# A change to a kernel

A Trainium2 kernel in raw Bass. Each change is traced through the code before it is run; then its result is given, and at the end why.

## The inputs

From the reference program:

~~~python
D_MODEL = 1024
BATCH = 1
SEQ = 512
DEPTH = 2
N_MIXERS = 2
SSM_GROUP = 16
SSM_GROUPS = D_MODEL // SSM_GROUP
SSM_STATE = 64
CONV_WIDTH = 3
FFN_HIDDEN = ((8 * D_MODEL + 3 * 256 - 1) // (3 * 256)) * 256
N_SSM_LAYERS = (DEPTH + 1) // 2
N_CONV_LAYERS = DEPTH // 2
RMS_EPS = 1e-6
DT_MIN = 1e-3
DT_MAX = 1e-1
N_ATTN_LAYERS = (DEPTH + 1) // 2
N_HGRN_LAYERS = DEPTH // 2
ATTN_HEAD_DIM = 64
ATTN_HEADS = D_MODEL // ATTN_HEAD_DIM
DILATED_PATTERNS = ((128, 1), (512, 4), (2048, 16))
N_GROUPS = len(DILATED_PATTERNS)
ROPE_THETA = 10000.0
HGRN_EXPAND = 128
HGRN_HEADS = D_MODEL // HGRN_EXPAND
HGRN_DK = HGRN_EXPAND
HGRN_DV = D_MODEL // HGRN_HEADS
HGRN_CHUNK = 64
D_FF = 4 * D_MODEL
LN_EPS = 1e-5
DEEPNORM_ALPHA = (2 * DEPTH) ** 0.25
DEEPNORM_BETA = (8 * DEPTH) ** -0.25
F32 = jnp.float32
_drawn_inputs = setup_inputs
def setup_inputs(seed=0):
    out = dict(first_inputs(seed))
    for name, value in second_inputs(seed + 1).items():
        if name != "x":
            out[name + "_2"] = value
    return out
def setup_inputs(seed=0):
    import zlib
    import numpy as np
    out = dict(_drawn_inputs(seed))
    spreads = {}
    factors = {'norm1_g': 4.498,
     'norm2_g': 6.319,
     'b_ada': 2.91,
     'ssm_a_re': 64.0,
     'ssm_a_im': 47.384,
     'ssm_log_step': 55.64,
     'ssm_b_re': 64.0,
     'ssm_b_im': 64.0,
     'ssm_c_re': 64.0,
     'ssm_c_im': 64.0,
     'final_g': 2.819,
     'hgrn_norm_g_2': 24.077,
     'lb_logits_2': 8.0}
    for name, (base, spread) in spreads.items():
        noise = np.random.default_rng([zlib.crc32(name.encode()), seed]).standard_normal(out[name].shape)
        drawn = base * np.exp(spread * noise) if base else spread * noise
        out[name] = __import__('jax').numpy.asarray(drawn.astype(out[name].dtype))
    for name, factor in factors.items():
        out[name] = (out[name] * factor).astype(out[name].dtype)
    return out
~~~

## The kernel

This version passes the check below. Parts that the changes do not touch are left out, as marked.

~~~python
import math
from contextlib import ExitStack
import numpy as np
from concourse import mybir
from concourse.alu_op_type import AluOpType as ALU
F32 = mybir.dt.float32
F32R = mybir.dt.float32r
BF16 = mybir.dt.bfloat16
I32 = mybir.dt.int32
ACT = mybir.ActivationFunctionType
AX = mybir.AxisListType
P = 128
D = 1024
T = 512
KT = D // P
HALF = 4 * 512
FFN0 = 2816
FFN1 = 4096
DFF_CHUNKS0 = (8, 8, 6)
# ... lines 20 to 23 left out
N_ADA = 24
NEG = -1.0e30
P_SSM = 0
P_FFN_A = P_SSM + 4
P_CONV = P_FFN_A + 17
P_CONVO = P_CONV + 8
P_FFN_B = P_CONVO + 2
P_ATTN = P_FFN_B + 17
P_ATTNO = P_ATTN + 24
P_FFN_C = P_ATTNO + 2
P_HGRN = P_FFN_C + 16
P_HGRNO = P_HGRN + 8
P_FFN_D = P_HGRNO + 2
N_PAIRS = P_FFN_D + 16
# ... lines 38 to 47 left out
def build(nc, debug, xT, xU, cT, adaw, bada, norms, s5a, s5bc, s5d, wstream, convw, lnp, hgn, lbl,
          rot, masks, hmask, consts, jsel, gsel, out, dbg=None):
    with ExitStack() as ctx:
# ... lines 51 to 55 left out
        X = sb("X", [P, KT, T])
        Gh = sb("Gh", [P, KT, T], F32R)
        Gl = sb("Gl", [P, KT, T], F32R)
        raw = sb("raw", [P, 2, HALF])
# ... lines 60 to 62 left out
        MODS = sb("MODS", [P, 96])
# ... lines 64 to 73 left out
        PS = ctx.enter_context(nc.psum_tensor("PS", [P, 8, 512], F32))
# ... lines 75 to 77 left out
        c_act = sb("c_act", [P, D], c=s5)
# ... lines 79 to 94 left out
        Et = sb("Et", [P, 2, 2, 9, 4, 16], c=s5)
# ... lines 96 to 100 left out
        Kf = sb("Kf", [P, 8, P], c=s5)
        u_s = sb("u_s", [P, 2, T], c=s5)
        U_s = sb("U_s", [P, 2, 8, NC_S5], c=s5)
# ... lines 104 to 115 left out
        tmp = sb("tmp", [P, 4, T])
        nv = sb("nv", [P, 3, T])
# ... lines 118 to 138 left out
        SS = sb("SS", [P, 7, P], c=hg)
# ... lines 140 to 142 left out
        adab = sb("adab", [P, 2, HALF], c=cv)
        c_act2 = sb("c_act2", [P, D], c=cv)
# ... lines 145 to 149 left out
        raw_in = [sem("raw_in0"), sem("raw_in1")]
        ada_used = sem("ada_used")
        ada2_in = [sem("ada2_in0"), sem("ada2_in1")]
        ada2_used, c2_in, c2_act = sem("ada2_used"), sem("c2_in"), sem("c2_act")
        split_h = sem("split_h")
        split_l = sem("split_l")
        acc_ready = sem("acc_ready")
        free_act = sem("free_act")
        free_dve = sem("free_dve")
# ... lines 159 to 161 left out
        nm_x = sem("nm_x")
        nm_sq = sem("nm_sq")
        nm_mm = sem("nm_mm")
        nm_xs = sem("nm_xs")
# ... lines 166 to 171 left out
        class Order:
            def __init__(self, eng, s):
                self.eng, self.s, self.n = eng, s, 0
            def step(self, ins):
                ins.then_inc(self.s, 1)
                self.n += 1
            def sync(self):
                self.eng.wait_ge(self.s, self.n)
# ... lines 180 to 182 left out
        s5_s = {n: sem("s5_" + n) for n in (
            "fir", "mods", "cact", "ab", "sel", "rn", "ru", "abu", "tab", "e", "f", "tr", "ftc", "kx", "kf", "inc",
            "xin", "inter", "yi", "y", "yv", "g", "gh", "gl", "u", "prm_a", "prm_v")}
# ... lines 186 to 195 left out
        HID = {"A": 0, "CV": 22, "B": 30, "C": 52, "D": 84}
        @block.sync
        def _(sp):
            for dst, src in ((cst[:, 0:3 * P], consts[:, :]), (c_act[:, :], cT), (S5A[:, :, :], s5a), (BC[:, :, :, :], s5bc),
                             (BM[:, :], hmask[:, 4 * P + T:4 * P + T + 64]), (NRM[:, :, :], norms),
                             (bada_s[:, :], bada[:, 0:48]), (S5D[:, :], s5d), (GS[:, :, :], gsel), (JS[:, :, :], jsel)):
                sp.dma_start(dst, src).then_inc(consts_in, 16)
            sp.dma_start(X[:, :, :], xT).then_inc(x_in, 16)
            for a in range(2):
                sp.dma_start(raw[:, a, :], adaw[a]).then_inc(raw_in[a], 16)
            sp.dma_start(XU[:, :, :], xU).then_inc(xu_in, 16)
            for a in range(2, N_ADA):
                sp.wait_ge(ada_used, a - 1)
                sp.dma_start(raw[:, a % 2, :], adaw[a]).then_inc(raw_in[a % 2], 16)
            for dst, src in ((LNP[:, :, :], lnp), (CW[:, :, :], convw), (HG[:, :], hgn), (LB[:, 0:2, :], lbl), (bada2[:, :], bada[:, 48:96])):
                sp.dma_start(dst, src).then_inc(late_in, 16)
            def load(p, widths, first=False):
                for h in range(2):
                    if first:
                        sp.wait_ge(ada_used, N_ADA - 1 + h)
                    else:
                        sp.wait_ge(split_l, 2 * p - 1 + h)
                    sp.dma_start(raw[:, h, 0:widths[h]], wstream[p][:, h * HALF:h * HALF + widths[h]]).then_inc(raw_in[h], 16)
# ... lines 219 to 253 stand in the diff
                    mm(PS[:, bank + 1, :], ones_d, nv[:, 0, :], start=True, stop=True).then_inc(nm_mean, 1)
            pe.wait_ge(consts_in, 160)
            norm_sums(0, 7, None)
# ... lines 257 to 298 left out
            for t in range(KT):
# ... lines 300 to 313 left out
                for g in range(8):
                    e, i = g // 4, g % 4
                    r = slice(64 * e, 64 * e + 64)
                    for c in range(2):
                        last = mm(PS[0:64, 5 + g // 4, (g % 4) * P:(g % 4) * P + P], Xin[r, c, i, 0:NC_S5],
                                  Et[r, b, c, 1:9, i, :], start=c == 0, stop=c == 1)
# ... lines 320 to 326 left out
            def wait_pair(p):
                pe.wait_ge(split_l, 2 * p + 2)
# ... lines 329 to 335 stand in the diff
                    if ready is not None and m == 0:
                        ready(k)
                    c0 = (k // 4) * HALF + (k % 4) * w + m * P
                    o = PS[:, 4 * s + m, :]
                    mm(o, Wh[:, s, c0:c0 + P], xl[:, k, :], start=k == 0, stop=False)
                    mm(o, Wl[:, s, c0:c0 + P], xh[:, k, :], start=False, stop=False)
                    last = mm(o, Wh[:, s, c0:c0 + P], xh[:, k, :], start=False, stop=k == kt - 1)
                    if k == kt - 1:
                        last.then_inc(acc_ready, 1 if m < nt - 1 else 5 - nt)
                if by_k:
                    for k in range(kt):
                        for m in range(nt):
                            one(k, m)
                else:
# ... lines 350 to 355 stand in the diff
                return lambda k: pe.wait_ge(hid_l, first + k + 1)
            def swiglu(p0, n, name):
                h0 = HID[name]
                p, done = p0, 0
                for ci, tiles in enumerate(DFF_CHUNKS0):
                    for j in range(tiles // 2):
                        first = ci == 0 and j == 0
# ... lines 363 to 372 stand in the diff
                        p = p0 + 4 * ci + j
# ... lines 374 to 398 stand in the diff
            for un in range(8):
                p = P_ATTN + 3 * un
                product(p, p % 2, KT, 4, Hh, Hl, by_k=un == 0, ready=after_norm(4) if un == 0 else None)
                product(p + 1, (p + 1) % 2, KT, 2, Hh, Hl)
# ... lines 403 to 414 left out
                pe.wait_ge(free_act, p2 + 1)
                pe.wait_ge(free_dve, p2 + 1)
# ... lines 417 to 441 left out
                for g in range(8):
# ... lines 443 to 450 left out
                    for j in range(6):
                        last = nc.tensor.transpose(PS[:, 4 + j // 4, (j % 4) * P:(j % 4) * P + P], Pr[:, j * P:(j + 1) * P], ident)
# ... lines 453 to 463 stand in the diff
                product(p, 0, KT, 4, Hh, Hl, by_k=un == 0, ready=after_norm(6) if un == 0 else None)
                wait_pair(p + 1)
# ... lines 466 to 475 left out
                for h in range(2):
# ... lines 477 to 484 left out
                    last.then_inc(hg_s["kt"], 1)
# ... lines 486 to 499 left out
                                          start=False, stop=c % 2 == 1, skip_group_check=True)
                    last.then_inc(hg_s["o"], 1)
# ... lines 502 to 518 stand in the diff
            def rsqrt_estimate(n):
                act.wait_ge(nm_v, n + 1)
                o.link(A(nv[:, 1, :], nv[:, 2, :], ACT.Ln))
                A(Rn[:, :], nv[:, 1, :], ACT.Exp, scale=-0.5).then_inc(nm_r0, 1)
            def split(p, widths):
                s = p % 2
                for h in range(2):
                    act.wait_ge(raw_in[h], 16 * (N_ADA // 2 + p + 1))
                    if h == 0 and p >= 2:
                        act.wait_ge(acc_ready, 4 * (p - 1))
                    nc.scalar.copy(Wh[:, s, h * HALF:h * HALF + widths[h]], raw[:, h, 0:widths[h]]).then_inc(split_h, 1)
            def ahead(p):
# ... lines 531 to 537 stand in the diff
                    act.wait_ge(nm_t, 8 * (n - 1) + k + 1)
                    if shift is None:
                        nc.scalar.copy(Hh[:, k, :], X[:, k, :]).then_inc(nm_h, 1)
# ... lines 541 to 543 left out
            A(c_act[:, :], c_act[:, :], ACT.Silu).then_inc(s5_s["cact"], 1)
# ... lines 545 to 558 left out
            for t in range(KT):
# ... lines 560 to 570 left out
                nc.scalar.copy(Gh[:, t, :], yg[:, :]).then_inc(s5_s["gh"], 1)
            act.wait_ge(s5_s["gl"], KT)
            act.wait_ge(s5_s["y"], KT)
            act.wait_ge(s5_s["mods"], 1)
            split(0, half_width(0))
            for j in range(4):
                p = P_SSM + j
# ... lines 578 to 581 left out
                    act.wait_ge(acc_ready, 4 * p + 3 + m)
                    A(tmp[:, m, :], PS[:, 4 * (p % 2) + 2 + m, :], ACT.Sigmoid).then_inc(hid_t, 1)
# ... lines 584 to 591 stand in the diff
                act.sem_inc(free_act, 1)
            def up_pair(p, func, g0, nt):
                ahead(p)
                for m in range(nt):
# ... lines 596 to 600 left out
                hc[0] += nt
                act_free(hc[0])
                for m in range(nt):
                    t = hc[1] + m
                    act.wait_ge(hid_f, 8 + t + 1)
                    nc.scalar.copy(Gh[:, g0 + m, :], tmp[:, t % 4, :]).then_inc(hid_h, 1)
                hc[1] += nt
            def down_pair(p):
                ahead(p)
                act.sem_inc(free_act, 1)
            def swiglu(p0):
                p = p0
                for tiles in DFF_CHUNKS0:
                    for j in range(tiles // 2):
                        up_pair(p, ACT.Silu, 2 * j, 2)
                        p += 1
                    for _ in range(2):
                        down_pair(p)
                        p += 1
            act.wait_ge(c2_in, 16)
            A(c_act2[:, :], c_act2[:, :], ACT.Silu).then_inc(c2_act, 1)
            swiglu(P_FFN_A)
            act.wait_ge(s5_s["mods"], 2)
            norm(2, lambda k: MODS[:, 48 + k:49 + k])
            act.wait_ge(lb_diff, 1)
            o.link(A(LB[:, 3, :], LB[:, 2, :], ACT.Sigmoid, scale=-1.0))
            A(LB[:, 2, :], LB[:, 2, :], ACT.Sigmoid).then_inc(lb_done, 1)
            for j in range(8):
                p = P_CONV + j
# ... lines 630 to 637 left out
                nc.scalar.copy(Gh[:, j, :], tmp[:, 3, :]).then_inc(hid_h, 1)
                hc[1] += 1
            for j in range(2):
                down_pair(P_CONVO + j)
            norm(3, lambda k: MODS[:, 72 + k:73 + k])
# ... lines 643 to 645 left out
            for un in range(8):
                p = P_ATTN + 3 * un
                for q in range(3):
                    ahead(p + q)
                    s = (p + q) % 2
                    if q == 2:
# ... lines 652 to 654 left out
                        act.sem_inc(free_act, 1)
                        continue
                    for m in range((4, 2)[q]):
# ... lines 658 to 661 left out
                        for a in range(4):
                            ins = nc.scalar.copy(swp[32 * a:32 * a + 32, :], PS[32 * (a ^ 1):32 * (a ^ 1) + 32, 4 * s + m, :])
                        ins.then_inc(at_s["swap"], 1)
                    act.wait_ge(at_s["swap"], nsw)
                    act.sem_inc(free_act, 1)
                for g in range(8):
# ... lines 668 to 672 left out
                    A(Pr[:, :], PS[:, b:b + 2, :].rearrange("p b n -> p (b n)")[:, 0:768], ACT.Exp, bias=sm[:, 0, g % 4:g % 4 + 1],
                      scale=0.125, accum_out=sm[:, 1, g % 4:g % 4 + 1]).then_inc(at_s["p"], 1)
# ... lines 675 to 681 left out
            def sq_relu(p0):
                for ci in range(4):
                    for j in range(4):
                        p = p0 + 4 * ci + j
                        if j < 2:
                            up_pair(p, ACT.Relu, 4 * j, 4)
                        else:
                            down_pair(p)
            sq_relu(P_FFN_C)
            norm(6, lambda k: LNP[:, 3, k:k + 1])
            for un in range(4):
# ... lines 693 to 698 left out
                for h in range(2):
# ... lines 700 to 705 left out
                    if h == 1:
                        act.wait_ge(hg_s["sg"], 3 * (g + 1))
                        act.sem_inc(free_act, 2)
                    act.wait_ge(hg_s["f"], g + 1)
                    A(tmp[:, 0, :], tmp[:, 1, :], ACT.Ln).then_inc(hg_s["ln"], 1)
# ... lines 711 to 715 left out
                    act.wait_ge(hg_s["kt"], g + 1)
# ... lines 717 to 721 left out
                    o.link(A(nv[:, 1, :], nv[:, 2, :], ACT.Ln))
                    A(Rn[:, :], nv[:, 1, :], ACT.Exp, scale=-0.5).then_inc(hg_s["r0"], 1)
                    act.wait_ge(hg_s["on"], g + 1)
                    nc.scalar.copy(Gh[:, g, :], tmp[:, 0, :]).then_inc(hg_s["gh"], 1)
            for j in range(2):
# ... lines 727 to 733 stand in the diff
        def _(dve):
            o = Order(dve, v_ord)
            V_ = nc.vector
            TT, TS, STT = V_.tensor_tensor, V_.tensor_scalar, V_.scalar_tensor_tensor
            link, step, sync = o.link, o.step, o.sync
            def low(p, widths):
                s = p % 2
                for h in range(2):
                    dve.wait_ge(split_h, 2 * p + h + 1)
                    w = slice(h * HALF, h * HALF + widths[h])
                    TT(Wl[:, s, w], raw[:, h, 0:widths[h]], Wh[:, s, w].bitcast(F32), ALU.subtract).then_inc(split_l, 1)
            def ahead(p):
                if p + 1 < N_PAIRS:
                    low(p + 1, half_width(p + 1))
            def newton(r, v, a, b):
                link(TT(a, r, r, ALU.mult))
                link(STT(b, a, -0.5, v, ALU.mult, ALU.mult))
# ... lines 751 to 756 stand in the diff
                link(TS(r, x, -87.0, 88.0, ALU.max, ALU.min))
                link(TS(q, r, 1.0 / math.log(2.0), 12582912.0, ALU.mult, ALU.add))
                link(TS(n, q, -12582912.0, None, ALU.add))
                link(STT(r, n, -0.693359375, r, ALU.mult, ALU.add))
                link(STT(r, n, 2.12194440e-4, r, ALU.mult, ALU.add))
# ... lines 762 to 768 left out
            lr, dt, li = pr[0], pr[1], S5A[:, 1, :]
            link(TS(lr, S5A[:, 0, :], -1e-4, None, ALU.min))
# ... lines 771 to 776 stand in the diff
            c1, c2 = 6.28125, 2 * math.pi - 6.28125
            c2h = float(np.float32(np.round(c2 * 2 ** 20) / 2 ** 20))
            link(STT(pr[6], pr[5], -c1, pr[4], ALU.mult, ALU.add))
            link(STT(pr[6], pr[5], -c2h, pr[6], ALU.mult, ALU.add))
# ... lines 781 to 786 stand in the diff
            link(TS(cos, pr[7], -2.0, 1.0, ALU.mult, ALU.add))
            ar, ai = AP_[:, 0, :, :], AP_[:, 1, :, :]
            step(V_.memset(ar[:, 0, :], 1.0))
            step(V_.memset(ai[:, 0, :], 0.0))
            step(TT(ar[:, 1, :], pr[3], cos, ALU.mult))
            link(TT(ai[:, 1, :], pr[3], sin, ALU.mult))
            def cmul(dr, di, xr, xi, yr, yi, t0, t1):
                step(TT(t0, xr, yr, ALU.mult))
                link(TT(t1, xi, yi, ALU.mult))
                link(TT(t0, t0, t1, ALU.subtract))
                step(TT(t1, xr, yi, ALU.mult))
                link(TT(di, xi, yr, ALU.mult))
                step(TT(di, di, t1, ALU.add))
                link(V_.tensor_copy(dr, t0))
# ... lines 801 to 804 left out
            link(V_.reciprocal(pr[17], pr[17]))
# ... lines 806 to 815 left out
            for lo, n in ((1, 1), (1, 2), (1, 4)):
                cmul(ar[:, n + 1:2 * n + 1, :], ai[:, n + 1:2 * n + 1, :], ar[:, 1:n + 1, :], ai[:, 1:n + 1, :],
# ... lines 818 to 823 stand in the diff
                src = (tw[:, 0, :], tw[:, 1, :]) if i <= 3 else (PW[:, 0, i - 4, :], PW[:, 1, i - 4, :])
                dst = (tw[:, 0, :], tw[:, 1, :]) if i < 2 else (PW[:, 0, max(i - 3, 0), :], PW[:, 1, max(i - 3, 0), :])
                if i == 3:
                    continue
# ... lines 828 to 839 left out
            link(TT(pr[12], pr[12], pr[12], ALU.mult))
# ... lines 841 to 876 stand in the diff
            link(STT(AB_f[:, 0, :], MODS[:, 8:16], 1.0, NRM[:, 0, :], ALU.add, ALU.mult))
            dve.sem_inc(s5_s["ab"], 1)
            dve.wait_ge(s5_s["sel"], 1)
            step(V_.tensor_copy(AB_U[:, :, :].rearrange("p g a -> p (g a)"), PS[:, 1, 0:P]))
            dve.wait_ge(s5_s["ru"], 1)
            link(V_.tensor_copy(RU[:, :], PS[:, 2, 0:NC_S5]))
            dve.sem_inc(s5_s["abu"], 1)
            dve.wait_ge(x_in, 16)
            dve.wait_ge(xu_in, 16)
            def s5_uf(t):
# ... lines 887 to 891 left out
                link(STT(u_s[:, b, :], X[:, t, :], AB_f[:, 0, t:t + 1], Rn[:, :], ALU.mult, ALU.mult))
# ... lines 893 to 897 left out
            def s5_kf(t):
# ... lines 899 to 901 left out
                for e in range(2):
                    r = slice(64 * e, 64 * e + 64)
                    ins = TT(Kf[r, :, 64 * e:64 * e + 64], PS[r, 3, :].rearrange("p (l n) -> p l n", l=8),
# ... lines 905 to 907 left out
                dve.sem_inc(s5_s["kf"], 1)
# ... lines 909 to 911 left out
            for t in range(KT):
# ... lines 913 to 935 left out
                dve.sem_inc(s5_s["xin"], 1)
# ... lines 937 to 944 left out
                STT(yv[:, :], u_s[:, b, :], S5D[:, t:t + 1], PS[:, 7, :], ALU.mult, ALU.add).then_inc(s5_s["yv"], 1)
                dve.wait_ge(s5_s["gh"], t + 1)
                TT(Gl[:, t, :], yg[:, :], Gh[:, t, :].bitcast(F32), ALU.subtract).then_inc(s5_s["gl"], 1)
            dve.wait_ge(ada_used, N_ADA)
            link(TT(MODS[:, 16:48], MODS[:, 16:48], bada_s[:, 16:48], ALU.add))
            link(STT(AM[:, 1, :], MODS[:, 32:40], 1.0, NRM[:, 1, :], ALU.add, ALU.mult))
            dve.sem_inc(s5_s["mods"], 1)
            low(0, half_width(0))
            for j in range(4):
                p = P_SSM + j
                ahead(p)
                for m in range(2):
                    t = 2 * j + m
                    dve.wait_ge(hid_t, t + 1)
# ... lines 959 to 973 stand in the diff
                    dve.wait_ge(nm_mm, 8 * n + 8)
                    STT(nv[:, 2, :], PS[:, bank, :], eps, nv[:, 0, :], ALU.add, ALU.add).then_inc(nm_v, 1)
                else:
                    dve.wait_ge(nm_mm, 8 * n + 8)
                    TS(nv[:, 2, :], PS[:, bank, :], eps, None, ALU.add).then_inc(nm_v, 1)
                dve.wait_ge(nm_r0, n + 1)
                newton(Rn[:, :], nv[:, 2, :], nv[:, 0, :], nv[:, 1, :])
                def scaled(k):
                    if ln is not None:
                        link(TT(tmp[:, k % 4, :], X[:, k, :], mu[:, :], ALU.subtract))
                        STT(tmp[:, k % 4, :], tmp[:, k % 4, :], gain(k), Rn[:, :], ALU.mult, ALU.mult).then_inc(nm_t, 1)
                    elif bias is None:
                        STT(X[:, k, :], X[:, k, :], gain(k), Rn[:, :], ALU.mult, ALU.mult).then_inc(nm_t, 1)
                    else:
                        STT(tmp[:, k % 4, :], X[:, k, :], gain(k), Rn[:, :], ALU.mult, ALU.mult).then_inc(nm_t, 1)
                def lowp(k):
                    hh = Hh[:, k, :].bitcast(F32)
                    if ln is not None:
                        dve.wait_ge(nm_t, 8 * (n - 1) + k + 1)
                        if last:
                            TS(X[:, k, :], tmp[:, k % 4, :], bias(k), None, ALU.add).then_inc(nm_l, 1)
# ... lines 995 to 997 left out
                        TT(Hl[:, k, :], X[:, k, :], hh, ALU.subtract).then_inc(nm_l, 1)
                    elif bias is None:
                        dve.wait_ge(nm_h, 8 * (n - 1) + k + 1)
                        TT(Hl[:, k, :], X[:, k, :], hh, ALU.subtract).then_inc(nm_l, 1)
                    else:
                        dve.wait_ge(nm_h, 8 * (n - 1) + k + 1)
                        STT(Hl[:, k, :], tmp[:, k % 4, :], bias(k), hh, ALU.add, ALU.subtract).then_inc(nm_l, 1)
# ... lines 1005 to 1010 left out
            def hidden_out(t, g):
                dve.wait_ge(hid_h, t + 1)
                TT(Gl[:, g, :], tmp[:, t % 4, :], Gh[:, g, :].bitcast(F32), ALU.subtract).then_inc(hid_l, 1)
            def ada2(a):
                dve.wait_ge(ada2_in[a % 2], 16 * (a // 2 + 1))
                for m in range(2):
                    w = adab[:, a % 2, m * D:(m + 1) * D]
                    ins = STT(w, w, 1.0, c_act2[:, :], ALU.mult, ALU.mult, accum_out=MODS[:, 48 + 2 * a + m:49 + 2 * a + m])
                    if m:
                        ins.then_inc(ada2_used, 1)
                    else:
                        step(ins)
            def up_swiglu(p, g0):
# ... lines 1024 to 1030 left out
                dve.sem_inc(free_dve, 1)
                for m in range(2):
# ... lines 1033 to 1046 stand in the diff
                for tiles in DFF_CHUNKS0:
                    for j in range(tiles // 2):
                        up_swiglu(p, 2 * j)
                        if P_FFN_A <= p < P_FFN_A + 12:
                            ada2(2 * (p - P_FFN_A))
# ... lines 1052 to 1068 stand in the diff
                        ahead(p)
                        for m in range(4):
                            t = hc[1] + m
                            dve.wait_ge(hid_t, hc[0] + m + 1)
                            TT(tmp[:, t % 4, :], tmp[:, t % 4, :], tmp[:, t % 4, :], ALU.mult).then_inc(hid_f, 1)
                        dve.sem_inc(free_dve, 1)
                        for m in range(4):
                            hidden_out(hc[1] + m, 4 * j + m)
# ... lines 1077 to 1087 stand in the diff
            for n, c0 in ((2, 56), (3, 80)):
                link(STT(AM[:, n, :], MODS[:, c0:c0 + 8], 1.0, NRM[:, n, :], ALU.add, ALU.mult))
            dve.sem_inc(s5_s["mods"], 1)
            norm(2, lambda k: AM[:, 2, k:k + 1], lambda k: MODS[:, 48 + k:49 + k], RMS_EPS)
            dve.wait_ge(late_in, 16 * 5)
            TT(LB[:, 2, :], LB[:, 1, :], LB[:, 0, :], ALU.subtract).then_inc(lb_diff, 1)
            link(V_.memset(CVb[:, 0:2], 0.0))
            for j in range(8):
                p = P_CONV + j
# ... lines 1097 to 1103 left out
                link(STT(tmp[:, 3, :], CVb[:, 1:T + 1], CW[:, 1, j:j + 1], tmp[:, 3, :], ALU.mult, ALU.add))
                link(STT(tmp[:, 3, :], CVb[:, 0:T], CW[:, 0, j:j + 1], tmp[:, 3, :], ALU.mult, ALU.add))
                TT(tmp[:, 3, :], tmp[:, 3, :], PS[:, 4 * s, :], ALU.mult).then_inc(hid_f, 1)
                dve.wait_ge(hid_f, 8 + t + 1)
                dve.sem_inc(free_dve, 1)
                dve.wait_ge(hid_h, t + 1)
                TT(Gl[:, j, :], tmp[:, 3, :], Gh[:, j, :].bitcast(F32), ALU.subtract).then_inc(hid_l, 1)
# ... lines 1111 to 1120 stand in the diff
            for un in range(8):
                p = P_ATTN + 3 * un
                for q in range(3):
                    ahead(p + q)
                    s = (p + q) % 2
                    if q == 2:
                        dve.sem_inc(free_dve, 1)
                        continue
# ... lines 1129 to 1137 left out
                    dve.sem_inc(free_dve, 1)
                def head_out(h):
# ... lines 1140 to 1142 left out
                    hi = Gh[rows, un, :].rearrange("p (n r) -> p r n", r=4)
                    link(V_.tensor_copy(hi, src))
                    TT(Gl[rows, un, :].rearrange("p (n r) -> p r n", r=4), src, hi.bitcast(F32), ALU.subtract).then_inc(at_s["otl"], 1)
                for g in range(8):
# ... lines 1147 to 1150 left out
                    link(V_.reduce_max(sm[:, 0, sl], PS[:, b:b + 2, :].rearrange("p b n -> p (b n)")[:, 0:768], AX.X))
# ... lines 1152 to 1154 left out
                    dve.wait_ge(at_s["p"], tot + 1)
                    link(V_.reciprocal(sm[:, 1, sl], sm[:, 1, sl]))
# ... lines 1157 to 1166 stand in the diff
            for un in range(4):
                p = P_HGRN + 2 * un
                ahead(p)
                ahead(p + 1)
                for h in range(2):
# ... lines 1172 to 1177 left out
                    dve.wait_ge(hg_s["ln"], g + 1)
                    V_.tensor_tensor_scan(tmp[:, 1, :], RST[:, :], tmp[:, 0, :], 0.0, ALU.mult, ALU.add).then_inc(hg_s["b"], 1)
# ... lines 1180 to 1190 left out
                    if h == 1:
                        dve.sem_inc(free_dve, 2)
                    dve.sem_inc(hg_s["ke"], 1)
# ... lines 1194 to 1196 left out
                    link(V_.tensor_copy(SS[:, 0, :], PS[:, 6, 0:P]))
                    for c in range(1, 7):
                        ins = STT(SS[:, c, :], SS[:, c - 1, :], tmp[:, 2, 64 * c + 63:64 * c + 64], PS[:, 6 + c % 2, (c // 2) * P:(c // 2) * P + P],
                                  ALU.mult, ALU.add)
                        if c < 6:
                            link(ins)
                        else:
                            ins.then_inc(hg_s["st"], 1)
                    dve.wait_ge(hg_s["ms"], g + 1)
                    TS(nv[:, 2, :], PS[:, 5, :], RMS_EPS, None, ALU.add).then_inc(hg_s["v2"], 1)
                    dve.wait_ge(hg_s["r0"], g + 1)
                    newton(Rn[:, :], nv[:, 2, :], nv[:, 0, :], nv[:, 1, :])
                    STT(tmp[:, 0, :], PS[:, 4, :], HG[:, g:g + 1], Rn[:, :], ALU.mult, ALU.mult).then_inc(hg_s["on"], 1)
# ... lines 1210 to 1219 stand in the diff
            g_ = nc.gpsimd
            n = [0]
            def link(ins):
                ins.then_inc(pord, 1)
# ... lines 1224 to 1226 left out
            pool.wait_ge(s5_s["tab"], 1)
            for t in range(KT):
# ... lines 1229 to 1250 left out
                link(TTg(Et[:, b, 0], etmp[:, 0], etmp[:, 1], ALU.subtract))
                link(TTg(etmp[:, 0], coef(0), mat(1), ALU.mult))
                link(TTg(etmp[:, 1], coef(1), mat(0), ALU.mult))
# ... lines 1254 to 1259 stand in the diff
           ffn_w_up_2, ffn_w_down_2):
    f = np.float32
# ... lines 1262 to 1268 left out
    a["cT"] = np.ascontiguousarray(np.broadcast_to(np.asarray(c), (P, D)))
    a["adaw"] = np.ascontiguousarray(np.asarray(w_ada).transpose(0, 2, 1).reshape(2 * N_ADA, 2, P, D).transpose(0, 2, 1, 3).reshape(2 * N_ADA, P, HALF))
# ... lines 1271 to 1284 left out
    def add(w, tiles=None, rows=slice(None)):
        k = w.shape[0] // P
        n = w.shape[1]
        w = w.reshape(k, P, n).transpose(1, 0, 2)
        blk = np.zeros((P, 2, HALF), f)
        blk[:, 0, :4 * n] = w[:, 0:4].reshape(P, -1)
        blk[:, 1, :(k - 4) * n] = w[:, 4:].reshape(P, -1)
        pairs.append(blk.reshape(P, 2 * HALF))
# ... lines 1293 to 1295 left out
    def swiglu(wi, wd):
        h = 0
        for tiles in DFF_CHUNKS0:
            for j in range(tiles // 2):
                c0 = h + 256 * j
                add(np.concatenate([wi[:, c0:c0 + 256], wi[:, FFN0 + c0:FFN0 + c0 + 256]], 1))
            for d_ in range(2):
                add(wd[h:h + tiles * P, 512 * d_:512 * d_ + 512])
            h += tiles * P
# ... lines 1305 to 1318 left out
    def sq_relu(wu, wd):
        for ci in range(4):
            for j in range(2):
                add(wu[:, 1024 * ci + 512 * j:1024 * ci + 512 * j + 512])
            for j in range(2):
                add(wd[1024 * ci:1024 * ci + 1024, 512 * j:512 * j + 512])
# ... lines 1325 to 1386 left out
~~~

## The check

Each version is built for the chip and then run in the instruction-level simulator with its race detector on. The run must end, and the outputs must be finite and agree with the reference within bounds. A version can fail by a data race, a semaphore race, a deadlock, NaN or inf, wrong values, a read of memory that it has not written, or a refusal by the build. The simulator fills memory that was never written with NaN and refuses most reads of bytes that still belong to an earlier tile.

## Change 1, to the kernel above

~~~diff
--- before.py
+++ after.py
@@ -219,35 +219,24 @@
             load(0, half_width(0), True)
             for p in range(1, N_PAIRS):
                 if p == P_ATTN + 2:
-                    sp.wait_ge(nm_x, 4)
+                    sp.wait_ge(nm_x, 8 * 4)
                     for dst, src in ((ROT[:, :, :], rot[:, :, :]), (MK0[:, :, :], masks[:, 0:4 * 512].rearrange("p (r k) -> p r k", r=4)),
                                      (MK1[:, :], masks[:, 4 * 512:4 * 512 + 256]), (identb[:, :], masks[:, 4 * 512 + 256:4 * 512 + 384])):
                         sp.dma_start(dst, src).then_inc(late_in, 16)
                 if p == P_HGRN + 2:
-                    sp.wait_ge(nm_x, 6)
+                    sp.wait_ge(nm_x, 8 * 6)
                     for dst, src in ((HM[:, :, :], hmask[:, 0:4 * P].rearrange("p (r k) -> p r k", r=4)), (RST[:, :], hmask[:, 4 * P:4 * P + T])):
                         sp.dma_start(dst, src).then_inc(late_in, 16)
                 load(p, half_width(p))
-                if p == P_SSM + 3:
-                    sp.dma_start(c_act2[:, :], cT).then_inc(c2_in, 16)
-                if P_FFN_A <= p < P_FFN_A + 12:
-                    for a in (2 * (p - P_FFN_A), 2 * (p - P_FFN_A) + 1):
-                        if a >= 2:
-                            sp.wait_ge(ada2_used, a - 1)
-                        sp.dma_start(adab[:, a % 2, :], adaw[N_ADA + a]).then_inc(ada2_in[a % 2], 16)
             sp.wait_ge(nm_l, 8 * 8)
             sp.dma_start(out, X[:, :, :]).then_inc(out_done, 16)
-            if debug:
-                pass
             sp.wait_ge(out_done, 16)
         @block.tensor
         def _(pe):
             mm = nc.tensor.matmul
-            def norm_sums(n, bank, ln):
-                if n > 0:
-                    pass
-                for k in range(KT):
-                    pe.wait_ge(nm_sq, 8 * (n - 0) + k + 1)
+            def norm_sums(n, bank, ln, ks=None):
+                for k in range(KT) if ks is None else ks:
+                    pe.wait_ge(nm_sq, 8 * n + k + 1)
                     mm(PS[:, bank, :], ones_d, sq[:, k % 2, :], start=k == 0, stop=k == KT - 1).then_inc(nm_mm, 1)
                 if ln is not None:
                     pe.wait_ge(nm_xs, ln + 1)
@@ -329,7 +318,7 @@
                 if not isinstance(p, int) or p >= 2:
                     pe.wait_ge(free_act, p - 1)
                     pe.wait_ge(free_dve, p - 1)
-            def product(p, s, kt, nt, xh, xl, by_k=False, ready=None):
+            def product(p, s, kt, nt, xh, xl, by_k=False, ready=None, between=None):
                 wait_pair(p)
                 w = nt * P
                 def one(k, m):
@@ -350,6 +339,8 @@
                     for m in range(nt):
                         for k in range(kt):
                             one(k, m)
+                        if between is not None:
+                            between(m)
             def after_norm(n):
                 return lambda k: pe.wait_ge(nm_l, 8 * (n - 1) + k + 1)
             def after_hidden(first):
@@ -363,10 +354,13 @@
                         product(p, p % 2, KT, 4, Hh, Hl, by_k=first, ready=after_norm(n) if first else None)
                         p += 1
                     for d in range(2):
-                        product(p, p % 2, tiles, 4, Gh, Gl, by_k=d == 0, ready=after_hidden(h0 + done) if d == 0 else None)
+                        if d == 1 and ci == 2:
+                            last_product(p, n + 1, tiles, DOWN)
+                        else:
+                            product(p, p % 2, tiles, 4, Gh, Gl, by_k=d == 0, ready=after_hidden(h0 + done) if d == 0 else None)
                         p += 1
                     done += tiles
-            def sq_relu(p0, n, name):
+            def sq_relu(p0, n, name, ln):
                 h0 = HID[name]
                 for ci in range(4):
                     for j in range(4):
@@ -374,25 +368,31 @@
                         first = ci == 0 and j == 0
                         if j < 2:
                             product(p, j % 2, KT, 4, Hh, Hl, by_k=first, ready=after_norm(n) if first else None)
+                        elif j == 3 and ci == 3:
+                            last_product(p, n + 1, KT, DOWN, ln)
                         else:
                             product(p, j % 2, KT, 4, Gh, Gl, by_k=j == 2, ready=after_hidden(h0 + 8 * ci) if j == 2 else None)
-            def stats_after(p, n, ln=None):
-                pe.wait_ge(free_act, p)
-                pe.wait_ge(free_dve, p)
-                norm_sums(n, 4 * ((p + 1) % 2), ln)
-            for j in range(4):
+            def last_product(p, n, kt, done, ln=None):
+                bank = 4 * ((p + 1) % 2)
+                def sums(m):
+                    if m == 1:
+                        pe.wait_ge(free_act, p)
+                        pe.wait_ge(free_dve, p)
+                    if m in done:
+                        norm_sums(n, bank, None, done[m])
+                product(p, p % 2, kt, 4, Gh, Gl, between=sums)
+                norm_sums(n, bank, ln, range(max(max(r) for r in done.values()) + 1, KT))
+            DOWN = {1: range(0, 2), 2: range(2, 4), 3: range(4, 6)}
+            for j in range(3):
                 product(P_SSM + j, j % 2, KT, 4, Gh, Gl, by_k=j == 0,
                         ready=(lambda k: pe.wait_ge(s5_s["gl"], k + 1)) if j == 0 else None)
-            stats_after(P_FFN_A - 1, 1)
+            last_product(P_SSM + 3, 1, KT, {3: range(0, 6)})
             swiglu(P_FFN_A, 1, "A")
-            stats_after(P_CONV - 1, 2)
             for j in range(8):
                 product(P_CONV + j, (P_CONV + j) % 2, KT, 3, Hh, Hl, by_k=j == 0, ready=after_norm(2) if j == 0 else None)
-            for j in range(2):
-                product(P_CONVO + j, (P_CONVO + j) % 2, KT, 4, Gh, Gl, by_k=j == 0, ready=after_hidden(HID["CV"]) if j == 0 else None)
-            stats_after(P_FFN_B - 1, 3)
+            product(P_CONVO, P_CONVO % 2, KT, 4, Gh, Gl, by_k=True, ready=after_hidden(HID["CV"]))
+            last_product(P_CONVO + 1, 3, KT, DOWN)
             swiglu(P_FFN_B, 3, "B")
-            stats_after(P_ATTN - 1, 4)
             def tokens(x, k, r, perm):
                 return x[:, k, r * P:(r + 1) * P] if not perm else x[:, k, :].rearrange("p (n r) -> p r n", r=4)[:, r, :]
             pe.wait_ge(late_in, 16 * 9)
@@ -453,11 +453,9 @@
                     last.then_inc(at_s["pt"], 1)
                 outputs(7)
                 pe.wait_ge(at_s["otl"], 2 * (un + 1))
-            for j in range(2):
-                product(P_ATTNO + j, (P_ATTNO + j) % 2, KT, 4, Gh, Gl)
-            stats_after(P_FFN_C - 1, 5, 0)
-            sq_relu(P_FFN_C, 5, "C")
-            stats_after(P_HGRN - 1, 6, 1)
+            product(P_ATTNO, P_ATTNO % 2, KT, 4, Gh, Gl)
+            last_product(P_ATTNO + 1, 5, KT, DOWN, 0)
+            sq_relu(P_FFN_C, 5, "C", 1)
             pe.wait_ge(late_in, 16 * 11)
             for un in range(4):
                 p = P_HGRN + 2 * un
@@ -502,17 +500,17 @@
                     pe.wait_ge(hg_s["sq"], g + 1)
                     mm(PS[:, 5, :], ones_h, sq[:, 0, :], start=True, stop=True).then_inc(hg_s["ms"], 1)
                     pe.wait_ge(hg_s["gl"], g + 1)
-            for j in range(2):
-                product(P_HGRNO + j, (P_HGRNO + j) % 2, KT, 4, Gh, Gl)
-            stats_after(P_FFN_D - 1, 7, 2)
-            sq_relu(P_FFN_D, 7, "D")
-            stats_after(N_PAIRS - 1, 8, 3)
+            product(P_HGRNO, P_HGRNO % 2, KT, 4, Gh, Gl)
+            last_product(P_HGRNO + 1, 7, KT, DOWN, 2)
+            sq_relu(P_FFN_D, 7, "D", 3)
         @block.scalar
         def _(act):
             o = Order(act, a_ord)
             A = nc.scalar.activation
             def squares(n):
                 for k in range(KT):
+                    if n:
+                        act.wait_ge(nm_x, 8 * (n - 1) + k + 1)
                     if 8 * n + k >= 2:
                         act.wait_ge(nm_mm, 8 * n + k - 1)
                     A(sq[:, k % 2, :], X[:, k, :], ACT.Square).then_inc(nm_sq, 1)
@@ -531,7 +529,6 @@
                 if p + 1 < N_PAIRS:
                     split(p + 1, half_width(p + 1))
             def norm(n, shift=None):
-                act.wait_ge(nm_x, n)
                 squares(n)
                 rsqrt_estimate(n)
                 for k in range(KT):
@@ -584,8 +581,6 @@
                 act.wait_ge(hid_t, 2 * j + 2)
                 act.sem_inc(free_act, 1)
             norm(1, lambda k: MODS[:, 24 + k:25 + k])
-            def hidden(t, bank, func, g, part="swiglu"):
-                pass
             hc = [8, 0]
             def act_free(n_hid_t):
                 act.wait_ge(hid_t, n_hid_t)
@@ -727,7 +722,6 @@
                 down_pair(P_HGRNO + j)
             norm(7, lambda k: LNP[:, 5, k:k + 1])
             sq_relu(P_FFN_D)
-            act.wait_ge(nm_x, 8)
             squares(8)
             rsqrt_estimate(8)
         @block.vector
@@ -751,6 +745,15 @@
                 link(STT(r, b, 1.5, r, ALU.add, ALU.mult))
             dve.wait_ge(consts_in, 160)
             pr = [prm[:, i, :] for i in range(24)]
+            def ada(a):
+                dve.wait_ge(raw_in[a % 2], 16 * (a // 2 + 1))
+                for m in range(2):
+                    w = raw[:, a % 2, m * D:(m + 1) * D]
+                    ins = STT(w, w, 1.0, c_act[:, :], ALU.mult, ALU.mult, accum_out=MODS[:, 2 * a + m:2 * a + m + 1])
+                    if m:
+                        ins.then_inc(ada_used, 1)
+                    else:
+                        step(ins)
             def exp_acc(dst, x):
                 n, r, q, m = pr[12], pr[13], pr[14], pr[15]
                 link(TS(m, x, -87.3, None, ALU.is_ge))
@@ -771,6 +774,8 @@
             exp_acc(dt, S5A[:, 2, :])
             link(TT(pr[2], lr, dt, ALU.mult))
             exp_acc(pr[3], pr[2])
+            dve.wait_ge(s5_s["cact"], 1)
+            ada(0)
             link(TT(pr[4], li, dt, ALU.mult))
             link(TS(pr[5], pr[4], 1.0 / (2 * math.pi), 12582912.0, ALU.mult, ALU.add))
             link(TS(pr[5], pr[5], -12582912.0, None, ALU.add))
@@ -781,6 +786,7 @@
             link(STT(pr[6], pr[5], -(c2 - c2h), pr[6], ALU.mult, ALU.add))
             link(TS(pr[6], pr[6], 3.1415925, -3.1415925, ALU.min, ALU.max))
             TS(pr[9], pr[6], 1.0, None, ALU.mult).then_inc(s5_s["prm_v"], 1)
+            ada(1)
             dve.wait_ge(s5_s["prm_a"], 2)
             sin, cos = pr[10], pr[7]
             link(TT(pr[7], pr[11], pr[11], ALU.mult))
@@ -818,6 +824,9 @@
                      rep(ar[:, n, :], n), rep(ai[:, n, :], n), prm[:, 12:12 + n, :], prm[:, 16:16 + n, :])
             cmul(QP[:, 0, 1:8, :], QP[:, 1, 1:8, :], ar[:, 1:8, :], ai[:, 1:8, :], rep(QP[:, 0, 0, :], 7), rep(QP[:, 1, 0, :], 7),
                  etmp[:, 0, 0:7, 0:2, :].rearrange("p m a h -> p m (a h)"), etmp[:, 1, 0:7, 0:2, :].rearrange("p m a h -> p m (a h)"))
+            dve.sem_inc(s5_s["tab"], 1)
+            ada(2)
+            ada(3)
             step(V_.tensor_copy(tw[:, 0, :], cos))
             link(V_.tensor_copy(tw[:, 1, :], sin))
             for i in range(9):
@@ -841,36 +850,27 @@
             link(V_.tensor_copy(RHO[:, :, :], pr[12].rearrange("p (i o) -> p i o", o=1).broadcast_to([P, 32, NC_S5])))
             step(V_.memset(RHO[:, :, 0:1], 0.0))
             step(V_.memset(CS[:, 0, :, 0:1], 1.0))
-            step(V_.memset(Kf[:, :, :], 0.0))
             step(V_.memset(Xin[:, :, :, 0:1], 0.0))
             link(V_.memset(CS[:, 1, :, 0:1], 0.0))
             for k in range(6):
                 n = 1 << k
                 def bc(x):
                     return x.rearrange("p (i o) -> p i o", o=1).broadcast_to([P, 32, n])
-                t0 = Et[:, :, :, :, :, :].rearrange("p a b c d e -> p (a b c d e)")[:, 0:32 * n].rearrange("p (i c) -> p i c", i=32)
-                t1 = Et[:, :, :, :, :, :].rearrange("p a b c d e -> p (a b c d e)")[:, 1024:1024 + 32 * n].rearrange("p (i c) -> p i c", i=32)
+                t0 = Kf[:, :, :].rearrange("p a b -> p (a b)")[:, 0:32 * n].rearrange("p (i c) -> p i c", i=32)
+                t1 = U_s[:, :, :, :].rearrange("p a b c -> p (a b c)")[:, 0:32 * n].rearrange("p (i c) -> p i c", i=32)
                 cmul(CS[:, 0, :, n:2 * n], CS[:, 1, :, n:2 * n], CS[:, 0, :, 0:n], CS[:, 1, :, 0:n],
                      bc(PW[:, 0, k, :]), bc(PW[:, 1, k, :]), t0, t1)
-            dve.sem_inc(s5_s["tab"], 1)
+                if k in (1, 3):
+                    ada(4 + k // 2)
+            step(V_.memset(Kf[:, :, :], 0.0))
             dve.wait_ge(nm_mm, 8)
             TS(yg[:, :], PS[:, 7, :], RMS_EPS, None, ALU.add).then_inc(nm_v, 1)
             dve.wait_ge(nm_r0, 1)
             link(TT(yv[:, :], u_s[:, 0, :], u_s[:, 0, :], ALU.mult))
             link(STT(yv[:, :], yv[:, :], -0.5, yg[:, :], ALU.mult, ALU.mult))
             STT(Rn[:, :], yv[:, :], 1.5, u_s[:, 0, :], ALU.add, ALU.mult).then_inc(s5_s["rn"], 1)
-            def ada(a):
-                dve.wait_ge(raw_in[a % 2], 16 * (a // 2 + 1))
-                for m in range(2):
-                    w = raw[:, a % 2, m * D:(m + 1) * D]
-                    ins = STT(w, w, 1.0, c_act[:, :], ALU.mult, ALU.mult, accum_out=MODS[:, 2 * a + m:2 * a + m + 1])
-                    if m:
-                        ins.then_inc(ada_used, 1)
-                    else:
-                        step(ins)
-            dve.wait_ge(s5_s["cact"], 1)
-            for a in range(8):
-                ada(a)
+            ada(6)
+            ada(7)
             dve.wait_ge(ada_used, 8)
             link(TT(MODS[:, 0:16], MODS[:, 0:16], bada_s[:, 0:16], ALU.add))
             step(V_.tensor_copy(AB_f[:, 1, :], MODS[:, 0:8]))
@@ -959,15 +959,11 @@
                     v = PS[:, 4 * (p % 2) + m, :]
                     STT(tmp[:, 2 + m, :], v, MODS[:, 16 + t:17 + t], tmp[:, m, :], ALU.mult, ALU.mult).then_inc(hid_f, 1)
                     dve.wait_ge(hid_f, t + 1)
-                    step(TT(X[:, t, :], X[:, t, :], tmp[:, 2 + m, :], ALU.add))
+                    TT(X[:, t, :], X[:, t, :], tmp[:, 2 + m, :], ALU.add).then_inc(nm_x, 1)
                 dve.sem_inc(free_dve, 1)
-            sync()
-            dve.sem_inc(nm_x, 1)
             def norm(n, gain, bias, eps, ln=None, last=False):
                 bank = 4 * ((LAST[n] + 1) % 2)
                 if ln is not None:
-                    xs = X[:, :, :].rearrange("p k t -> p t k")
-                    V_.tensor_reduce(nv[:, 0, :], xs, AX.X, ALU.add).then_inc(nm_xs, 1)
                     dve.wait_ge(nm_mean, ln + 1)
                     link(V_.tensor_copy(mu[:, :], PS[:, bank + 1, :]))
                     link(STT(nv[:, 0, :], mu[:, :], -1.0, mu[:, :], ALU.mult, ALU.mult))
@@ -1033,14 +1029,30 @@
                     hidden_out(hc[1] + m, g0 + m)
                 hc[0] += 2
                 hc[1] += 2
-            def down(p, m0, add):
+            def down(p, m0, add, final=None, ln=False):
                 ahead(p)
                 for m in range(4):
                     dve.wait_ge(acc_ready, 4 * p + m + 1)
-                    step(add(m0 + m, PS[:, 4 * (p % 2) + m, :]))
-                sync()
+                    ins = add(m0 + m, PS[:, 4 * (p % 2) + m, :])
+                    if final is None:
+                        step(ins)
+                        continue
+                    ins.then_inc(nm_x, 1)
+                    k = m0 + m
+                    if ln and k:
+                        dve.wait_ge(nm_x, 8 * (final - 1) + k + 1)
+                        sync()
+                        ins = TT(nv[:, 0, :], X[:, 0, :] if k == 1 else nv[:, 0, :], X[:, k, :], ALU.add)
+                        if k < KT - 1:
+                            step(ins)
+                        else:
+                            ins.then_inc(nm_xs, 1)
+                if final is None:
+                    sync()
+                else:
+                    dve.wait_ge(nm_x, 8 * (final - 1) + m0 + 4)
                 dve.sem_inc(free_dve, 1)
-            def swiglu(p0, g2):
+            def swiglu(p0, g2, n):
                 p = p0
                 if p0 == P_FFN_A:
                     dve.wait_ge(c2_act, 1)
@@ -1052,17 +1064,17 @@
                             ada2(2 * (p - P_FFN_A) + 1)
                         p += 1
                     for d in range(2):
-                        down(p, 4 * d, lambda k, ps: STT(X[:, k, :], ps, MODS[:, g2 + k:g2 + k + 1], X[:, k, :], ALU.mult, ALU.add))
+                        down(p, 4 * d, lambda k, ps: STT(X[:, k, :], ps, MODS[:, g2 + k:g2 + k + 1], X[:, k, :], ALU.mult, ALU.add),
+                             n if tiles == DFF_CHUNKS0[2] else None)
                         if P_FFN_A <= p < P_FFN_A + 12:
                             ada2(2 * (p - P_FFN_A))
                             ada2(2 * (p - P_FFN_A) + 1)
                         p += 1
-                dve.sem_inc(nm_x, 1)
             def deepnorm(first):
                 if first:
                     return lambda k, ps: STT(X[:, k, :], X[:, k, :], ALPHA, ps, ALU.mult, ALU.add)
                 return lambda k, ps: TT(X[:, k, :], X[:, k, :], ps, ALU.add)
-            def sq_relu(p0):
+            def sq_relu(p0, n):
                 for ci in range(4):
                     for j in range(2):
                         p = p0 + 4 * ci + j
@@ -1077,11 +1089,10 @@
                         hc[0] += 4
                         hc[1] += 4
                     for d in range(2):
-                        down(p0 + 4 * ci + 2 + d, 4 * d, deepnorm(ci == 0))
-                dve.sem_inc(nm_x, 1)
+                        down(p0 + 4 * ci + 2 + d, 4 * d, deepnorm(ci == 0), n if ci == 3 else None, True)
             LAST = {1: P_FFN_A - 1, 2: P_CONV - 1, 3: P_FFN_B - 1, 4: P_ATTN - 1, 5: P_FFN_C - 1, 6: P_HGRN - 1, 7: P_FFN_D - 1, 8: N_PAIRS - 1}
             norm(1, lambda k: AM[:, 1, k:k + 1], lambda k: MODS[:, 24 + k:25 + k], RMS_EPS)
-            swiglu(P_FFN_A, 40)
+            swiglu(P_FFN_A, 40, 2)
             dve.wait_ge(late_in, 16 * 5)
             dve.wait_ge(ada2_used, N_ADA)
             link(TT(MODS[:, 48:96], MODS[:, 48:96], bada2[:, :], ALU.add))
@@ -1111,10 +1122,9 @@
                 hc[0] += 1
                 hc[1] += 1
             for j in range(2):
-                down(P_CONVO + j, 4 * j, lambda k, ps: STT(X[:, k, :], ps, MODS[:, 64 + k:65 + k], X[:, k, :], ALU.mult, ALU.add))
-            dve.sem_inc(nm_x, 1)
+                down(P_CONVO + j, 4 * j, lambda k, ps: STT(X[:, k, :], ps, MODS[:, 64 + k:65 + k], X[:, k, :], ALU.mult, ALU.add), 3)
             norm(3, lambda k: AM[:, 3, k:k + 1], lambda k: MODS[:, 72 + k:73 + k], RMS_EPS)
-            swiglu(P_FFN_B, 88)
+            swiglu(P_FFN_B, 88, 4)
             norm(4, lambda k: NRM[:, 4, k:k + 1], None, RMS_EPS)
             nsw = 0
             dve.wait_ge(late_in, 16 * 9)
@@ -1157,10 +1167,9 @@
                     TS(Pr[:, :], Pr[:, :], sm[:, 1, sl], None, ALU.mult).then_inc(at_s["pn"], 1)
                 head_out(1)
             for j in range(2):
-                down(P_ATTNO + j, 4 * j, deepnorm(True))
-            dve.sem_inc(nm_x, 1)
+                down(P_ATTNO + j, 4 * j, deepnorm(True), 5, True)
             norm(5, lambda k: LNP[:, 0, k:k + 1], lambda k: LNP[:, 1, k:k + 1], LN_EPS, ln=0)
-            sq_relu(P_FFN_C)
+            sq_relu(P_FFN_C, 6)
             norm(6, lambda k: LNP[:, 2, k:k + 1], lambda k: LNP[:, 3, k:k + 1], LN_EPS, ln=1)
             dve.wait_ge(late_in, 16 * 11)
             dve.wait_ge(lb_done, 1)
@@ -1210,10 +1219,9 @@
                     dve.wait_ge(hg_s["gh"], g + 1)
                     TT(Gl[:, g, :], tmp[:, 0, :], Gh[:, g, :].bitcast(F32), ALU.subtract).then_inc(hg_s["gl"], 1)
             for j in range(2):
-                down(P_HGRNO + j, 4 * j, deepnorm(True))
-            dve.sem_inc(nm_x, 1)
+                down(P_HGRNO + j, 4 * j, deepnorm(True), 7, True)
             norm(7, lambda k: LNP[:, 4, k:k + 1], lambda k: LNP[:, 5, k:k + 1], LN_EPS, ln=2)
-            sq_relu(P_FFN_D)
+            sq_relu(P_FFN_D, 8)
             norm(8, lambda k: LNP[:, 6, k:k + 1], lambda k: LNP[:, 7, k:k + 1], LN_EPS, ln=3, last=True)
         @block.gpsimd
         def _(pool):
@@ -1254,6 +1262,12 @@
                 link(TTg(etmp[:, 0], etmp[:, 0], etmp[:, 1], ALU.add))
                 link(g_.tensor_scalar(Et[:, b, 1], etmp[:, 0], -1.0, None, ALU.mult))
                 pool.sem_inc(s5_s["e"], 1)
+            pool.wait_ge(split_l, 4)
+            pool.dma_start(c_act2[:, :], cT).then_inc(c2_in, 16)
+            for a in range(N_ADA):
+                if a >= 2:
+                    pool.wait_ge(ada2_used, a - 1)
+                pool.dma_start(adab[:, a % 2, :], adaw[N_ADA + a]).then_inc(ada2_in[a % 2], 16)
 def layout(x, c, norm1_g, norm2_g, w_ada, b_ada, ssm_a_re, ssm_a_im, ssm_log_step, ssm_b_re, ssm_b_im, ssm_c_re, ssm_c_im,
            ssm_d, ssm_w_out, conv_w_in, conv_w, conv_w_out, w_ffn_in, w_ffn_out, final_g, attn_w_in_2, attn_w_out_2,
            hgrn_w_in_2, hgrn_w_out_2, hgrn_norm_g_2, lb_logits_2, ln_mix_g_2, ln_mix_b_2, ln_ffn_g_2, ln_ffn_b_2,
~~~

### Trace

**Step 1. Inventory.**
- SP: the table loads wait on `nm_x` 32 and 48. The `c_act2` and `adab` loads leave this queue.
- PE: `norm_sums` gains `ks`, `product` gains `between`, and `last_product` replaces `stats_after`. These touch bank `4*((p+1)%2)`, `nm_sq`, `nm_mm`, `free_act` and `free_dve`.
- ACT: `squares` waits on `nm_x` per tile, and the whole-norm waits go.
- DVE, tables: `ada(0..7)` is scattered through the table code, `tab` is raised earlier, the CS scratch moves from `Et` to `Kf` and `U_s`, and the `Kf` memset comes later.
- DVE, residual: `down` gains `final` and `ln`, and `nm_x` counts tiles. `nv[:,0,:]` becomes a running sum and the `tensor_reduce` goes.
- Pool: after its S5 loop it waits `split_l` 4 and issues the `c_act2` and `adab` DMAs.

**Step 2. `nm_x` counts.** The SSM loop gives one increment per t, so 8. FFN_A passes final 2 only where `tiles == DFF_CHUNKS0[2]`. The chunks are 8, 8, 6, so only the last matches, with 4+4 increments: 16. CONVO gives 24, FFN_B 32, ATTNO 40, FFN_C 48 (`ci == 3` only), HGRNO 56, FFN_D 64. ACT's wait `8*(n-1)+k+1` for n=4, k=0 is 25, the first tile of FFN_B's last chunk. For n=8, k=7 it is 64. SP's 32 and 48 are the ends of norms 4 and 6's inputs, the same points as the old 4 and 6. Only DVE increments this semaphore, in order. The counts agree.

**Step 3. Does `last_product` deadlock?** Take FFN_A's last pair, p=20 (P_FFN_A=4, 17 pairs), n=2.
- PE finishes m=0 and m=1, then waits for `free_act` and `free_dve` ≥ 20, which means pairs 0 to 19 are released. Neither needs pair 20's own release.
- PE then needs `nm_sq` 17 and 18. ACT reaches `squares(2)` after `ahead(20)`, that is `split(21)`, which needs `acc_ready` ≥ 80 (pairs up to 19) and raw data whose load waits for `low(20)`. Neither depends on later work of pair 20.
- X[0] and X[1] come from pair 19. Square k=2 waits `nm_mm` 17, which PE's m=1 sums supply.
- At m=3 the sums are k=4,5, whose inputs are pair 20's m=0 and m=1 results, already signalled by `acc_ready`. The tail is `range(6, 8)`.
No cycle results.

For SSM p=3 the dictionary is `{3: range(0,6)}`. ACT gets to `squares(1)` only after the sigmoids of m=2 and m=3, and both products are issued before the `between(3)` call. X[0..5] come from pairs 0 to 2, and X[6], X[7] from pair 3. For N_PAIRS-1, `ahead` does nothing. The order is live.

**Step 4. PSUM.** For p=20 products write banks 0 to 3 and the sums write bank 4*(21%2)=4. Readers of banks 4 to 7 for pair 19 are behind the two `free` waits at m=1, which precede every sums call. DVE raises `free_dve` after `dve.wait_ge(nm_x, 8 * (final - 1) + m0 + 4)`, so its PSUM reads are complete. `start` is true only at k=0. Interleaved products start groups in other banks, and the Trainium skill's PSUM page limits the clearing by a starting matmul to its own bank, so the partial statistic survives. DVE reads `4*((LAST[n]+1)%2)`: LAST[2]=20, bank 4. Does pair 21 overwrite it too early? Its first matmul waits `nm_l` through `after_norm`, which follows the statistic's read. The parity change in `sq_relu` from `j % 2` to `p % 2` is neutral: P_FFN_C=74 and P_FFN_D=100 are even.

**Step 5. `sq` reuse.** For k=0, ACT waits `nm_mm` 8n-1, the read of the previous norm's k=6. For k=2 it waits 8n+1. Before norm 7, HGRN also uses `sq[:,0]`. ACT's wait on `hg_s["on"]` follows DVE's wait on `hg_s["ms"]`, raised by the reading matmul, so that read has ended.

**Step 6. LayerNorm sum.** For final=5: k=0 writes X[0]. k=1 waits `nm_x` 34, syncs, and writes `nv[:,0]` from X[0]+X[1]. k=2 waits 35 and `sync()`, since the k=1 sum was a `step`. At k=7 the increment is `nm_xs`; PE waits `ln + 1`. Four norms give 1 to 4. Is `nv[:,0]` overwritten before PE reads it? DVE waits `nm_mean` before its next `nv[:,0]` write. The previous mean's read was waited for likewise. The sum is sequential over eight tiles, at most a rounding difference.

**Step 7. Removed syncs on X.** The SSM residual add no longer joins v_ord. The next DVE access to X and its tmp operand is in norm(1), behind `nm_mm` 16. That implies ACT's squares, which waited `nm_x` up to 8. Norm writes into X always come after `nm_mm` 8n+8, so no square still reads it.

**Step 8. Moved `ada`.** Order: 0, 1, 2, 3, then k=1 gives `4+0`=4, k=3 gives `4+1`=5, then 6, 7. `ada(0)` sits behind `cact` and its own `raw_in` wait. SP's adaw[2] waits `ada_used` 1. ACT's Silu is the first printed ACT work after the definitions, and lines 541 to 543 before it are left out. The DVE parameter value that ACT needs (`prm_v`) is issued before `ada(1)`, so that exchange stays live. The `ada` function is now defined before its first call.

**Step 9. CS scratch.** At k=5, n=32, each view is 32·32=1024 elements. `Kf` has 8·128=1024. `U_s` has 2·8·NC_S5, and CS doubles to 64 columns, so it is 1024 with NC_S5=64. `Kf` is zeroed after the last `cmul`, whose final `link` has waited, and before `s5_kf`; the `link` calls in between wait for the memset. `U_s` holds S5 inputs that need Rn, computed later. No live data is lost.

**Step 10. Early `tab`.** Pool may now write `Et` and `etmp` while DVE builds PW, RHO and CS. The old `Et` collision is removed by step 9. DVE's printed `etmp` use, the QP `cmul`, ends in a `link` before `tab`. AP_ and QP are complete there. Pool's lines 1229 to 1250 and DVE's 828 to 839 are left out, so a read of PW by Pool or an `etmp` temporary on DVE cannot be excluded, nor is either printed.

**Step 11. Pool DMAs.** These write buffers of context `cv`, allocated after the `s5` ones. `split_l` 4 means `low(1)` finished, which needs ACT's `split(1)`. ACT issues that after waiting `s5_s["gl"]` KT, `s5_s["y"]` KT and `mods`. PE's S5 reads precede `y`, and DVE's ada reads precede `mods` through `ada_used` 24 and a `link`. Pool's own Et work is linked. The old gate was later, yet the printed SSM pairs use no `s5` buffer: they work on Gh, Gl, W, tmp, MODS and X, among others. For buffer reuse, a=2 waits `ada2_used` 1 and a=23 waits 22. `ada2` runs 24 times over 12 pairs. Each `ada2_in` semaphore has one DMA in flight. Plain copies on the Pool queue are legal.

**Step 12. Weighing.** No printed line shows a fault. The riskiest new access is Pool's `Et`/`etmp` writing during DVE's table construction. It is closed by the scratch views on `Kf` and `U_s` and the linked `cmul` before `sem_inc(s5_s["tab"], 1)`, with a residue in the unprinted lines. The interleaved statistics are closed by the two `free` waits at m=1. The forecast is that the version passes; a data race in the S5 setup is the next likeliest result.

Verdict before the run: it passes the check (chance of passing: 80 in 100).

### Result

The version deadlocked.

~~~text
DeadlockException: Deadlock detected!
simulate(): machine quiescent with 42 timeline(s) still parked — deadlock:
  core 0 I-15122: parked on SemWait { wait: SyncWait { sync_type: semaphore, id: 131, ant_name: Some("s5_mods"), wait_mode: sem_ge_imm, wait_value: Some(2), wait_reg: None }, receive_overhead_ns: 4 }
  core 0 I-18566: parked on SemWait { wait: SyncWait { sync_type: semaphore, id: 114, ant_name: Some("acc_ready"), wait_mode: sem_ge_imm, wait_value: Some(83), wait_reg: None }, receive_overhead_ns: 7 }
  core 0 I-208: parked on SemWait { wait: SyncWait { sync_type: semaphore, id: 113, ant_name: Some("split_l"), wait_mode: sem_ge_imm, wait_value: Some(45), wait_reg: None }, receive_overhead_ns: 0 }
  core 0 I-21833: parked on SemWait { wait: SyncWait { sync_type: semaphore, id: 96, ant_name: Some("barrier_Pool_Activation_PE_DVE_SP_gather"), wait_mode: sem_ge_imm, wait_value: Some(4), wait_reg: None }, receive_overhead_ns: 8 }
  core 0 I-3249: parked on SemWait { wait: SyncWait { sync_type: semaphore, id: 121, ant_name: Some("nm_sq"), wait_mode: sem_ge_imm, wait_value: Some(17), wait_reg: None }, receive_overhead_ns: 29 }
[cut]
~~~

## Trying a fix

The printed waits form a cycle; the message is cut after them. PE waits `nm_sq` 17, the k=0 sum of norm 2 (8·2+0+1), inside pair 20's `last_product` after m=1. ACT supplies it in `squares(2)`, but is parked before `norm(2, ...)` on `s5_mods` 2. DVE raises that only after `swiglu(P_FFN_A, 40, 2)`, and is parked in pair 20's `down` on `acc_ready` 83 = 4·20+2+1, the m=2 product that PE has not issued. SP's `split_l` 45 = 2·23-1 is a follower. Moving the sums into pair 20 by `last_product(p, n + 1, tiles, DOWN)` set it off. ACT must square before that wait. Only the shift reads MODS, so the wait belongs after `rsqrt_estimate`. No other printed ACT wait before a norm has this slip.

~~~diff
--- before.py
+++ after.py
@@ -532,4 +532,6 @@
                 squares(n)
                 rsqrt_estimate(n)
+                if n == 2:
+                    act.wait_ge(s5_s["mods"], 2)
                 for k in range(KT):
                     act.wait_ge(nm_t, 8 * (n - 1) + k + 1)
@@ -616,5 +618,4 @@
             A(c_act2[:, :], c_act2[:, :], ACT.Silu).then_inc(c2_act, 1)
             swiglu(P_FFN_A)
-            act.wait_ge(s5_s["mods"], 2)
             norm(2, lambda k: MODS[:, 48 + k:49 + k])
             act.wait_ge(lb_diff, 1)
~~~

ACT now reaches `squares(2)` behind only `nm_x` and `nm_mm`, so PE gets `nm_sq` 17 and issues m=2. DVE then finishes pair 20 and raises `mods` to 2 before its own norm(2), so the moved wait cannot close a cycle, and every shift still follows it. The counts are unchanged. The remaining risk is a second fault in the later norms, such as the running LayerNorm sum or an unprinted ACT wait before norm 4 or 5; the printed counts there agree. Chance of passing: 85 in 100.

The patched version passed the check.

The pass confirms that the cycle was the fault and bears out the new place of the wait; the patched version was not run on a chip. It cures the deadlock and leaves the sums inside the product. One forecast phrase is false: "behind only `nm_x` and `nm_mm`" omits the waits of `ahead(20)`. The phrase "every shift still follows it" holds for norm 2 and later; the shifts of norm 1 come before the wait in both versions. The wait is now redundant: `rsqrt_estimate(2)` waits for `nm_v` 3, raised after `mods`.

## Why change 1 failed

The deciding rule comes from the code: no wait before a producer may depend on work queued behind its consumer. Before the change, `stats_after(P_CONV - 1, 2)` followed the whole product, so DVE could finish FFN_A and raise `mods` without any square of norm 2. A chip would likely hang too (not run), since the Trainium skill's page on debugging hangs names unsatisfiable semaphore waits as a cause.

The trace in hindsight. Step 3 went wrong. It took exactly this pair, p=20, and said "ACT reaches `squares(2)` after `ahead(20)`", then closed with "No cycle results." It followed the waits inside `split(21)` but assumed that nothing stood between the end of ACT's `swiglu(P_FFN_A)` and `norm(2, ...)`. The printed ACT program has `act.wait_ge(s5_s["mods"], 2)` there. Looking up its second increment, just before DVE's `norm(2, ...)` and after all of `swiglu`, shows that it needs the m=2 and m=3 products of pair 20, which stand behind the sums. That closes the loop before any run.

Step 12 repeated the error by saying that no printed line shows a fault and that the two `free` waits closed the interleaved statistics. Those waits order PSUM reuse; they say nothing of how ACT reaches its squares. Step 7 is also wrong, without harm, that the next DVE access to the tmp operand is in norm(1): for the first three SSM pairs, the next pair's `STT(tmp[:, 2 + m, :], ...)` rewrites it, behind the `hid_f` wait of the tile in between, which covers the earlier read. The semaphore counts in steps 2 and 5, and step 3's `nm_sq` 17, agree with the code. The data race in the S5 setup that step 12 ranked next is not in the message, and the patched version passed with that code untouched.

To carry over. When a consumer's wait is moved ahead of work that used to precede it, as here into the middle of a product, list every wait on the producing engine between its previous work and the awaited increment, including waits for unrelated parameters, and check that none needs the work now queued behind the consumer's wait.
